# A change to a kernel

A Trainium2 kernel in raw Bass. Each change is traced through the code before it is run; then its result is given, and at the end why.

## The inputs

From the reference program:

~~~python
D_MODEL = 1024
BATCH = 1
SEQ = 256
DEPTH = 2
EPS = 1e-6
D_MIX = D_MODEL
LRU_WIDTH = D_MIX // 2
LRU_BLOCKS = 8
LRU_BLOCK_W = LRU_WIDTH // LRU_BLOCKS
LRU_C = 8.0
CONV_W = 4
N_HEADS = 8
QK_NOPE = 64
QK_ROPE = 32
V_HEAD = 64
Q_LORA = 256
KV_LORA = 128
ROPE_THETA = 10000.0
Q_BLOCK = 128
IN_SPLITS = (LRU_WIDTH, 2 * LRU_WIDTH, 2 * LRU_WIDTH + Q_LORA,
             2 * LRU_WIDTH + Q_LORA + KV_LORA)
IN_COLS = 2 * LRU_WIDTH + Q_LORA + KV_LORA + QK_ROPE
D_FF_DENSE = 2816
N_EXPERTS = 8
TOP_K = 2
D_FF_EXPERT = 1792
N_DENSE = (DEPTH + 1) // 2
N_MOE = DEPTH // 2
kernel_name = "hymba_rglru_mla_moe_trunk"
_drawn_inputs = setup_inputs
def setup_inputs(seed: int = 0) -> dict:
    key = jax.random.key(seed)
    ks = jax.random.split(key, 32)
    f32 = jnp.float32
    def nrm(k, shape, fan_in):
        return jax.random.normal(k, shape, f32) * (fan_in ** -0.5)
    def gain(k, shape):
        return 1.0 + 0.02 * jax.random.normal(k, shape, f32)
    def bias(k, shape):
        return 0.02 * jax.random.normal(k, shape, f32)
    u = jax.random.uniform(ks[10], (DEPTH, LRU_WIDTH), f32, minval=0.9, maxval=0.999)
    a0 = u ** (1.0 / LRU_C)
    lru_lambda = jnp.log(a0) - jnp.log1p(-a0)
    return {
        "x": jax.random.normal(ks[0], (BATCH, SEQ, D_MODEL), f32),
        "positions": jnp.broadcast_to(jnp.arange(SEQ, dtype=jnp.int32), (BATCH, SEQ)),
        "norm_mix": gain(ks[1], (DEPTH, D_MODEL)),
        "w_in": nrm(ks[2], (DEPTH, D_MODEL, IN_COLS), D_MODEL),
        "conv_w": nrm(ks[3], (DEPTH, CONV_W, LRU_WIDTH), CONV_W),
        "conv_b": bias(ks[4], (DEPTH, LRU_WIDTH)),
        "lru_wa": nrm(ks[5], (DEPTH, LRU_BLOCKS, LRU_BLOCK_W, LRU_BLOCK_W), LRU_BLOCK_W),
        "lru_ba": bias(ks[6], (DEPTH, LRU_BLOCKS, LRU_BLOCK_W)),
        "lru_wx": nrm(ks[7], (DEPTH, LRU_BLOCKS, LRU_BLOCK_W, LRU_BLOCK_W), LRU_BLOCK_W),
        "lru_bx": bias(ks[8], (DEPTH, LRU_BLOCKS, LRU_BLOCK_W)),
        "lru_lambda": lru_lambda,
        "q_norm": gain(ks[11], (DEPTH, Q_LORA)),
        "w_uq": nrm(ks[12], (DEPTH, Q_LORA, N_HEADS * (QK_NOPE + QK_ROPE)), Q_LORA),
        "kv_norm": gain(ks[13], (DEPTH, KV_LORA)),
        "w_ukv": nrm(ks[14], (DEPTH, KV_LORA, N_HEADS * (QK_NOPE + V_HEAD)), KV_LORA),
        "w_out": nrm(ks[15], (DEPTH, D_MIX, D_MODEL), D_MIX),
        "norm_ffn": gain(ks[16], (DEPTH, D_MODEL)),
        "dense_w_gate": nrm(ks[17], (N_DENSE, D_MODEL, D_FF_DENSE), D_MODEL),
        "dense_w_up": nrm(ks[18], (N_DENSE, D_MODEL, D_FF_DENSE), D_MODEL),
        "dense_w_down": nrm(ks[19], (N_DENSE, D_FF_DENSE, D_MODEL), D_FF_DENSE),
        "router_w": nrm(ks[20], (N_MOE, D_MODEL, N_EXPERTS), D_MODEL),
        "expert_w_gate": nrm(ks[21], (N_MOE, N_EXPERTS, D_MODEL, D_FF_EXPERT), D_MODEL),
        "expert_w_up": nrm(ks[22], (N_MOE, N_EXPERTS, D_MODEL, D_FF_EXPERT), D_MODEL),
        "expert_w_down": nrm(ks[23], (N_MOE, N_EXPERTS, D_FF_EXPERT, D_MODEL), D_FF_EXPERT),
        "norm_final": gain(ks[24], (D_MODEL,)),
    }
def setup_inputs(seed=0):
    import zlib
    import numpy as np
    out = dict(_drawn_inputs(seed))
    spreads = {}
    factors = {'lru_ba': 21.452, 'lru_bx': 8.0, 'q_norm': 5.045, 'kv_norm': 3.364, 'norm_final': 8.116}
    for name, (base, spread) in spreads.items():
        noise = np.random.default_rng([zlib.crc32(name.encode()), seed]).standard_normal(out[name].shape)
        drawn = base * np.exp(spread * noise) if base else spread * noise
        out[name] = __import__('jax').numpy.asarray(drawn.astype(out[name].dtype))
    for name, factor in factors.items():
        out[name] = (out[name] * factor).astype(out[name].dtype)
    return out
~~~

## The kernel

This version passes the check below. Parts that the changes do not touch are left out, as marked.

~~~python
import math
from contextlib import ExitStack
import numpy as np
import concourse.bass as bass
from concourse import mybir
P = 128
F32, F32R, I32, U32 = mybir.dt.float32, mybir.dt.float32r, mybir.dt.int32, mybir.dt.uint32
ALU = mybir.AluOpType
ACT = mybir.ActivationFunctionType
AX = mybir.AxisListType.X
EPS = 1e-6
CONV_W = 4
# ... lines 13 to 15 left out
HALF = QK_ROPE // 2
ROPE_THETA = 10000.0
TOP_K = 2
# ... lines 19 to 21 left out
CHUNK = 2048
FW = 256
MASKED = -1e30
def trunk(nc, x, positions, norm_mix, w_in, conv_w, conv_b, lru_wa, lru_ba, lru_wx, lru_bx,
          lru_lambda, q_norm, w_uq, kv_norm, w_ukv, w_out, norm_ffn, dense_w_gate, dense_w_up,
          dense_w_down, router_w, expert_w_gate, expert_w_up, expert_w_down, norm_final, out):
    DEPTH, D, IN_COLS = w_in.shape
    SEQ = x.shape[1]
    NB = SEQ // P
    KT = D // P
    LW = conv_w.shape[2]
    LT = LW // P
    QL, KVL = w_uq.shape[1], w_ukv.shape[1]
    CT = (QL + KVL) // P
    ZT = IN_COLS - 2 * LW
    E = expert_w_gate.shape[1]
# ... lines 38 to 43 stand in the diff
        order = []
        for s in range(units + 2):
            if s < units:
                order += [("gu", s, 0), ("gu", s, 1)]
# ... lines 48 to 50 left out
    DENSE_ORDER = ffn_order(DENSE_UNITS)
    EXPERT_ORDER = ffn_order(UNITS)
    FIRST = {("mix", 0): 0, ("dense", 0): MIX_CHUNKS,
             ("mix", 1): MIX_CHUNKS + len(DENSE_ORDER)}
    EXPERT0 = FIRST["mix", 1] + MIX_CHUNKS
    PER_JOB = len(EXPERT_ORDER)
    assert PER_JOB % RAW == 0 and PER_JOB % SPLIT == 0
    DENSE_U = DENSE_UNITS * NB
    SLOTS = 3
    ctx = ExitStack()
    with ctx:
        def sb(name, shape, dt=F32):
            return ctx.enter_context(nc.sbuf_tensor(name, shape, dt))
        def sem(name):
            return ctx.enter_context(nc.semaphore(name))
# ... lines 66 to 68 left out
        xs = sb("xs", [P, NB, D])
        xn = sb("xn", [P, NB, D])
        act_hi = sb("act_hi", [P, KT, SEQ], F32R)
        act_lo = sb("act_lo", [P, KT, SEQ], F32R)
        sm_hi = sb("sm_hi", [P, SLOTS, NB, FW], F32R)
# ... lines 74 to 83 stand in the diff
        ts = sb("ts", [P, LT, SEQ])
        kcat = sb("kcat", [P, NB, N_HEADS, QK])
        vv = sb("vv", [P, NB, N_HEADS, V_HEAD])
        cn = tr[:, 0:CT, :].rearrange("p t n -> p (t n)").rearrange("p (b n) -> p b n", b=NB)
        qcat = xn[:, :, 0:N_HEADS * QK].rearrange("p b (h d) -> p b h d", h=N_HEADS)
        qkT = sb("qkT", [QK, 2, 2 * SEQ])
        pr = sb("pr", [P, 2, 3 * P])
        pT = sb("pT", [P, 2, 3 * P])
        rope_a = ts[:, 0, :].rearrange("p (h d) -> p h d", h=N_HEADS)
# ... lines 93 to 98 stand in the diff
        prm = sb("prm", [P, 102])
        lru_c = sb("lru_c", [P, 3, DEPTH * LT])
        pos_i = sb("pos_i", [P, NB], I32)
# ... lines 102 to 104 left out
        turn = yg[:, 1, 0:2 * NB * HALF].rearrange("p (w b n) -> p w b n", w=2, b=NB)
# ... lines 106 to 115 left out
        nmx = sb("nmx", [P, 2, 2])
        rs = sb("rs", [P, 2, 2])
        ri = sb("ri", [P, 2, 2])
# ... lines 119 to 143 stand in the diff
        landed = [sem(f"landed{i}") for i in range(RAW)]
        hi_made, lo_made = sem("hi_made"), sem("lo_made")
        used = sem("used")
        x_in, rows_in, pos_in, rw_in, wout_s = sem("x_in"), sem("rows_in"), sem("pos_in"), sem("rw_in"), sem("stored")
        bd_in, grow_in = sem("bd_in"), sem("grow_in")
        bd_zero, consts = sem("bd_zero"), sem("consts")
        prm_t, prm_r = sem("prm_t"), sem("prm_r")
        lam_e, lru_r = sem("lam_e"), sem("lru_r")
        angle_r, trig_r = sem("angle_r"), sem("trig_r")
        ss_r, rstd_r, xn_a, xn_v = sem("ss_r"), sem("rstd_r"), sem("xn_a"), sem("xn_v")
        nT, nT_hi, nT_lo = sem("nT"), sem("nT_hi"), sem("nT_lo")
        xl_r, yg_r = sem("xl_r"), sem("yg_r")
        zss_r, zrstd_r, cn_r, kr_r, kr_c = sem("zss_r"), sem("zrstd_r"), sem("cn_r"), sem("kr_r"), sem("kr_c")
        cT, cT_hi, cT_lo = sem("cT"), sem("cT_hi"), sem("cT_lo")
        q_c, q_r, k_a, k_v = sem("q_c"), sem("q_r"), sem("k_a"), sem("k_v")
        xc_r, gate_p, gate_t = sem("xc_r"), sem("gate_p"), sem("gate_t")
        sq_r, gin_r, gth_r, gg_r, iw_r = sem("sq_r"), sem("gin_r"), sem("gth_r"), sem("gg_r"), sem("iw_r")
        lru_o, lru_hi, lru_lo = sem("lru_o"), sem("lru_hi"), sem("lru_lo")
        qkT_p, qkT_r, s_p, s_r, p_r, pn_r, pT_p, pT_r, o_p, o_hi, o_lo = (
            sem("qkT_p"), sem("qkT_r"), sem("s_p"), sem("s_r"), sem("p_r"), sem("pn_r"), sem("pT_p"),
            sem("pT_r"), sem("o_p"), sem("o_hi"), sem("o_lo"))
        mix_r = sem("mix_r")
        gu_p, sg_r, hid_r, hT_p, hT_hi, hT_lo = (
            sem("gu_p"), sem("sg_r"), sem("hid_r"), sem("hT_p"), sem("hT_hi"), sem("hT_lo"))
        y_r = sem("y_r")
# ... lines 169 to 178 stand in the diff
            n = [0]
            def step(*ins):
                n[0] += 1
                ins[-1].then_inc(s, 1)
                eng.wait_ge(s, n[0])
# ... lines 184 to 190 left out
        def nth(first, c, i=0):
            return first + c + i * PER_JOB
# ... lines 193 to 203 left out
        def load_ffn(eng, order, first, gate, up, down, i=0):
            g, u = by_tile(gate), by_tile(up)
            d = down.rearrange("(s p j) n -> s p (j n)", p=P, j=2)
            for c, (kind, s, k) in enumerate(order):
                r = raw[:, raw_slot(first, c), :]
                eng.wait_ge(lo_made, nth(first, c, i) - RAW + 1)
# ... lines 210 to 212 left out
                        eng.dma_start(dst[:, :, w, :], src[:, 4 * k:4 * k + 4, s * FW:(s + 1) * FW]
                                      ).then_inc(landed[raw_slot(first, c)], 16)
                else:
# ... lines 216 to 224 stand in the diff
                if s >= 2:
                    chunk(c)
                    c += 1
                if s + 1 < units:
                    chunk(c)
                    c += 1
                if s >= 1:
                    turned(s - 1)
                if s + 1 < units:
# ... lines 234 to 239 stand in the diff
                    if b < nb - 1:
                        act.wait_ge(gu_p, s + 1)
                    else:
                        act.wait_ge(used, gu_done(s))
                    o = b if nb == 2 else s % 2
                    act.activation(sg[:, o, :], bank[4 + o][:, 0:FW], ACT.Silu).then_inc(sg_r, 1)
            def turned(s):
                for b in range(nb):
                    act.wait_ge(hT_p, u0 + nb * s + b + 1)
                    o = b if nb == 2 else s % 2
                    act.activation(sm_hi[:, s % SLOTS, b, :], bank[6 + o][:, 0:FW], ACT.Copy).then_inc(hT_hi, 1)
            return finish, turned
        def vec_unit_ops(dve, nb, u0):
            def finish(s):
                for b in range(nb):
                    dve.wait_ge(sg_r, u0 + nb * s + b + 1)
                    o = b if nb == 2 else s % 2
                    dve.tensor_tensor(hid[:, o, :], sg[:, o, :], bank[4 + o][:, FW:2 * FW], ALU.mult).then_inc(hid_r, 1)
            def turned(s):
                for b in range(nb):
                    dve.wait_ge(hT_hi, u0 + nb * s + b + 1)
                    o = b if nb == 2 else s % 2
                    dve.tensor_tensor(sm_lo[:, s % SLOTS, b, :], bank[6 + o][:, 0:FW],
                                      sm_hi[:, s % SLOTS, b, :].bitcast(F32), ALU.subtract).then_inc(hT_lo, 1)
            return finish, turned
        block = ctx.enter_context(nc.Block())
        @block.sync
        def _(sp):
# ... lines 268 to 283 left out
            def load_mix(l):
                first = FIRST["mix", l]
                for c, (wd, k, src) in enumerate(mix_sources(l)):
# ... lines 287 to 290 left out
                    for j in range(2):
                        ks, ns = ((slice(j * k // 2, (j + 1) * k // 2), slice(0, wd)) if k > 1 else
                                  (slice(0, 1), slice(j * wd // 2, (j + 1) * wd // 2)))
                        sp.dma_start(dst[:, ks, ns], src[:, ks, ns]).then_inc(landed[s], 16)
# ... lines 295 to 299 left out
            sp.wait_ge(bd_zero, 1)
            load_gates(0)
            load_mix(0)
            sp.wait_ge(gate_p, 1)
# ... lines 304 to 306 left out
            def job(i, e):
                load_ffn(sp, EXPERT_ORDER, EXPERT0, *(w[0, bass.ds(e, 1)].rearrange("o a b -> (o a) b")
                                                      for w in (expert_w_gate, expert_w_up, expert_w_down)), i=i)
# ... lines 310 to 318 stand in the diff
                sp.wait_ge(out_r, b + 1)
                sp.dma_start(out[0, b * P:(b + 1) * P, :], xn[:, b, :]).then_inc(wout_s, 16)
            sp.wait_ge(wout_s, 16 * NB)
        @block.gpsimd
        def _(pool):
# ... lines 324 to 330 left out
            pool.affine_select(out=ident[:], in_=ident[:], compare_op=ALU.not_equal, fill=1.0, base=0,
                               pattern=[[-1, P]], channel_multiplier=1)
# ... lines 333 to 336 left out
            pool.iota(i8[:], pattern=[[1, E]], base=0, channel_multiplier=0,
                      allow_small_or_imprecise_dtypes=True).then_inc(consts, 1)
# ... lines 339 to 342 left out
            for l in range(DEPTH):
# ... lines 344 to 359 left out
                pool.tensor_tensor(gg[:], gg[:], yg[:], ALU.mult).then_inc(gg_r, 1)
# ... lines 361 to 365 left out
            pool.wait_ge(lru_o, DEPTH)
            pool.dma_start(rw.rearrange("p (k e) -> p k e", k=KT), router_w[0].rearrange("(k p) e -> p k e", p=P)).then_inc(rw_in, 16)
            pool.dma_start(grow, norm_ffn[1].partition_broadcast(P)).then_inc(grow_in, 16)
            step(pool.memset(before, 1.0))
# ... lines 370 to 379 stand in the diff
        def _(act):
            step = stepper(act, a_ch)
            def hi(first, c, width=CHUNK, i=0):
                act.wait_ge(landed[raw_slot(first, c)], 32 * raw_turn(first, c, i))
                if isinstance(i, int) and i == 0 and first + c < SPLIT:
                    pass
                else:
                    act.wait_ge(used, nth(first, c, i) - SPLIT + 1)
                act.activation(w_hi[:, split_slot(first, c), 0:width], raw[:, raw_slot(first, c), 0:width],
                               ACT.Copy).then_inc(hi_made, 1)
# ... lines 390 to 395 left out
            def norm_split(k, gain0):
                for j in range(4):
                    act.wait_ge(nT, 4 * k + j + 1)
                    for t in range(2):
                        kt = 2 * j + t
                        ins = act.activation(act_hi[:, kt, :], bank[4 * (k % 2) + j][:, t * SEQ:(t + 1) * SEQ], ACT.Copy,
                                             scale=prm[:, gain0 + kt:gain0 + kt + 1])
# ... lines 403 to 410 left out
            for l in range(DEPTH):
# ... lines 412 to 458 left out
                for t in range(LT):
# ... lines 460 to 462 left out
                    ins = act.activation(tb[:, t, :], bank[4 + t // 2][:, (t % 2) * SEQ:(t % 2 + 1) * SEQ], ACT.Tanh,
                                         scale=0.5, bias=lru_c[:, 2, c:c + 1])
# ... lines 465 to 511 left out
                act.activation(act_hi[:, 0:LT, :], ts[:], ACT.Copy).then_inc(lru_hi, 1)
# ... lines 513 to 517 left out
                if l == 0:
                    f0 = FIRST["dense", 0]
# ... lines 520 to 555 stand in the diff
            step = stepper(dve, v_ch)
            def lo(first, c, width=CHUNK, i=0):
                s = split_slot(first, c)
                dve.wait_ge(hi_made, nth(first, c, i) + 1)
                dve.tensor_tensor(w_lo[:, s, 0:width], raw[:, raw_slot(first, c), 0:width],
                                  w_hi[:, s, 0:width].bitcast(F32), ALU.subtract).then_inc(lo_made, 1)
            def norm(k):
                dve.wait_ge(rstd_r, k + 1)
                dve.tensor_scalar(xn[:, 1, :], xs[:, 1, :], rstd[:, 1:2], None, ALU.mult).then_inc(xn_v, 1)
            def norm_split(k, gain0):
                for j in range(4):
                    dve.wait_ge(nT_hi, 4 * k + j + 1)
                    for t in range(2):
                        kt = 2 * j + t
# ... lines 570 to 612 left out
            for l in range(DEPTH):
# ... lines 614 to 728 left out
                dve.tensor_tensor(act_lo[:, 0:LT, :], ts[:], act_hi[:, 0:LT, :].bitcast(F32), ALU.subtract).then_inc(lru_lo, 1)
# ... lines 730 to 738 left out
                if l == 0:
                    f0 = FIRST["dense", 0]
# ... lines 741 to 747 stand in the diff
                            ins = dve.tensor_tensor(xs[:, b, 512 * j:512 * j + 512], xs[:, b, 512 * j:512 * j + 512], bank[2 * b + j][:], ALU.add)
                    ins.then_inc(y_r, 1)
# ... lines 750 to 755 stand in the diff
                ins = dve.max(top[:, b, :], lg[:, b, :])
            step(ins)
            dve.tensor_tensor(dif[:].unsqueeze(2), top[:, :, 0:1], top[:, :, 1:2], ALU.subtract).then_inc(lg_r, 1)
# ... lines 759 to 762 left out
            for b in range(NB):
                for k in range(TOP_K):
# ... lines 765 to 832 stand in the diff
            dve.wait_ge(xn_a, 2 * DEPTH + 1)
            for b in range(NB):
                dve.tensor_tensor(xn[:, b, :], xn[:, b, :], grow, ALU.mult).then_inc(out_r, 1)
        @block.tensor
        def _(pe):
            def chunk(first, c, i=0):
                pe.wait_ge(lo_made, nth(first, c, i) + 1)
                return split_slot(first, c)
# ... lines 841 to 844 left out
            def ffn_products(nb, units, order, first, u0, i):
                y0 = 0 if nb == 2 else 2
                def gate_up(s):
                    for b in range(nb):
                        if nb == 2 and s:
                            pe.wait_ge(hid_r, u0 + nb * (s - 1) + b + 1)
                        if nb == 1 and s != 1:
                            pe.wait_ge(hid_r, u0 + max(s - 1, 0))
                    for k in range(2):
                        c = order.index(("gu", s, k))
                        sl = chunk(first, c, i)
                        for b in range(nb):
                            o = bank[4 + (b if nb == 2 else s % 2)]
                            m = slice(b * P, (b + 1) * P)
                            for kk in range(4):
                                kt = 4 * k + kk
                                n = slice(kk * 2 * FW, (kk + 1) * 2 * FW)
                                ins = three(o[:], act_hi[:, kt, m], act_lo[:, kt, m], w_hi[:, sl, n], w_lo[:, sl, n],
                                            start=(kt == 0), stop=(kt == KT - 1))
                            if b == nb - 1:
                                ins.then_inc(used, 1)
                            elif k == 1:
                                ins.then_inc(gu_p, 1)
                def turn(s):
                    for b in range(nb):
                        u = u0 + nb * s + b
                        o = b if nb == 2 else s % 2
                        pe.wait_ge(hid_r, u + 1)
                        if nb == 2 and s:
                            pe.wait_ge(hT_lo, u - nb + 1)
                        if nb == 1 and s != 1:
                            pe.wait_ge(hT_lo, u0 + max(s - 1, 0))
                        h = hid[:, o, :].rearrange("p (n j) -> p j n", j=2)
                        for j in range(2):
                            ins = pe.transpose(bank[6 + o][:, j * P:(j + 1) * P], h[:, j, :], ident[:])
                        ins.then_inc(hT_p, 1)
                def down(s):
                    sl = chunk(first, order.index(("down", s, 0)), i)
                    for b in range(nb):
                        pe.wait_ge(hT_lo, u0 + nb * s + b + 1)
                        for j in range(2):
                            m = slice(j * P, (j + 1) * P)
                            for n in range(2):
                                w = slice(j * D + 512 * n, j * D + 512 * (n + 1))
                                ins = three(bank[y0 + 2 * b + n][:], sm_hi[:, s % SLOTS, b, m], sm_lo[:, s % SLOTS, b, m],
# ... lines 890 to 902 stand in the diff
                for kt in range(KT):
                    for b in range(NB):
                        c = (kt % 2) * SEQ + b * P
# ... lines 906 to 908 left out
            pe.wait_ge(consts, 1)
            pe.wait_ge(rows_in, 16 * 9)
            pe.transpose(bank[0][:, 0:102], rows, ident[0:102, 0:102]).then_inc(prm_t, 1)
            pe.wait_ge(prm_r, 1)
            for l in range(DEPTH):
# ... lines 914 to 916 left out
                for w in range(2):
                    for k in range(2):
# ... lines 919 to 922 left out
                        for kk in range(4):
                            kt = 4 * k + kk
# ... lines 925 to 930 left out
                for k in range(2):
# ... lines 932 to 934 left out
                    for kk in range(4):
                        kt = 4 * k + kk
# ... lines 937 to 1028 left out
                for c in range(4):
# ... lines 1030 to 1032 left out
                    for kk in range(2):
                        kt = 2 * c + kk
                        for b in range(NB):
                            for j in range(2):
                                m, n = slice(b * P, (b + 1) * P), slice(kk * D + 512 * j, kk * D + 512 * (j + 1))
                                ins = three(bank[2 * b + j][:], act_hi[:, kt, m], act_lo[:, kt, m], w_hi[:, s, n], w_lo[:, s, n],
                                            start=(kt == 0), stop=(kt == KT - 1))
                    ins.then_inc(used, 1)
# ... lines 1041 to 1047 stand in the diff
                for kt in range(KT):
                    ins = three(bank[0][:, b * E:(b + 1) * E], act_hi[:, kt, m], act_lo[:, kt, m], rw_hi[:, kt * E:(kt + 1) * E], rw_lo[:, kt * E:(kt + 1) * E],
                                start=(kt == 0), stop=(kt == KT - 1))
            ins.then_inc(lg_p, 1)
            pe.wait_ge(pick_r, 1)
            pe.wait_ge(consts, 2)
            pe.matmul(bank[1][:, 0:E], before, pick[:, 0, :], start=True, stop=True)
            pe.matmul(bank[1][:, E:2 * E], before, pick[:, 1, :], start=True, stop=False)
            pe.matmul(bank[1][:, E:2 * E], ones, pick[:, 0, :], start=False, stop=True)
# ... lines 1057 to 1089 stand in the diff
        'norm_final']
def kernel(**inputs):
    import concourse.bacc as _bacc
# ... lines 1093 to 1102 left out
~~~

## The check

Each version is built for the chip and then run in the instruction-level simulator with its race detector on. The run must end, and the outputs must be finite and agree with the reference within bounds. A version can fail by a data race, a semaphore race, a deadlock, NaN or inf, wrong values, a read of memory that it has not written, or a refusal by the build. The simulator fills memory that was never written with NaN and refuses most reads of bytes that still belong to an earlier tile.

## Change 1, to the kernel above

~~~diff
--- before.py
+++ after.py
@@ -38,6 +38,8 @@
     DENSE_UNITS = dense_w_gate.shape[2] // FW
     UNITS = expert_w_gate.shape[3] // FW
     SCALE = 1.0 / math.sqrt(QK)
+    MORE = (NB * P * TOP_K) // (P + 1)
+    JOBS = E + MORE
     assert NB == 2 and DEPTH == 2 and KT == 8 and LT == 4 and UNITS == 7 and SEQ == 256
     MIX_CHUNKS = 12
     def ffn_order(units):
@@ -74,10 +76,11 @@
         sm_lo = sb("sm_lo", [P, SLOTS, NB, FW], F32R)
         c_hi = sm_hi[:, :, 0, :]
         c_lo = sm_lo[:, :, 0, :]
-        xl = sb("xl", [P, LT, CONV_W - 1 + SEQ])
         xc = sb("xc", [P, LT, SEQ])
         yg = sb("yg", [P, LT, SEQ])
         gg = sb("gg", [P, LT, SEQ])
+        mixer_base = nc.sbuf_base
+        xl = sb("xl", [P, LT, CONV_W - 1 + SEQ])
         ta = sb("ta", [P, LT, SEQ])
         tb = sb("tb", [P, LT, SEQ])
         tr = sb("tr", [P, LT, SEQ])
@@ -93,6 +96,7 @@
         rope_b = ts[:, 1, :].rearrange("p (h d) -> p h d", h=N_HEADS)
         kr = sb("kr", [P, NB, QK_ROPE])
         gate_bd = sb("gate_bd", [P, 2, LT, P])
+        mixer_end = nc.sbuf_base
         ident = sb("ident", [P, P])
         mask = sb("mask", [P, 3 * P])
         rows = yg[0:102, 3, 0:P]
@@ -119,25 +123,34 @@
         grow = xc[:, :, :].rearrange("p t n -> p (t n)")
         sg = yg[:, 0:2, :]
         hid = yg[:, 2:4, :]
-        ysb = tr[:, :, :].rearrange("p t n -> p (t n)")
-        sel_s = ta[:, 0, :].rearrange("p (b n) -> p b n", b=NB)
-        sel_g = ta[:, 1, :].rearrange("p (b n) -> p b n", b=NB)
-        sel_t = ta[:, 2, :].rearrange("p (b n) -> p b n", b=NB)
+        expert_at = [mixer_base]
+        def over(name, shape, dt=F32R):
+            at = (expert_at[0] + 31) // 32 * 32
+            expert_at[0] = at + 4 * int(np.prod(shape[1:]))
+            assert expert_at[0] <= mixer_end
+            return nc.alloc_sbuf_tensor_at(name, shape, dt, offset=at)
+        xg_hi, xg_lo = over("xg_hi", [P, NB, D]), over("xg_lo", [P, NB, D])
+        y_hi, y_lo = over("y_hi", [P, D]), over("y_lo", [P, D])
+        sel = over("sel", [P, NB, P])
+        sel_t = over("sel_t", [P, NB, P])
+        xgain = over("xgain", [P, NB, D], F32)
+        wide = over("wide", [P, 2, MORE, NB, E], F32)
+        cur = over("cur", [P, 2, NB], F32)
+        ygate = over("ygate", [P, 1], F32)
         before = gg[:, 0, 0:P]
         ones = gg[:, 0, P:2 * P]
         slot = gg[:, 1, 0:P]
-        slot2 = gg[:, 1, P:2 * P]
         rw = gg[:, 3, 0:KT * E]
         rw_hi, rw_lo = (w[:, 0, 1, 0:KT * E] for w in (sm_hi, sm_lo))
         lg, top, topi, topf = (gg[:, 2, 16 * k:16 * k + 16].rearrange("p (b e) -> p b e", b=NB) for k in range(4))
         topi = topi.bitcast(U32)
         oh = gg[:, 2, 64:64 + 2 * NB * E].rearrange("p (k b e) -> p k b e", k=2, b=NB)
-        pick, gates, place = (gg[:, 3, 64 + 16 * k:80 + 16 * k].rearrange("p (b e) -> p b e", b=NB) for k in range(3))
+        pick = gg[:, 3, 64:80].rearrange("p (b e) -> p b e", b=NB)
+        gates, place = (gg[:, 3, 80 + NB * JOBS * k:80 + NB * JOBS * (k + 1)].rearrange("p (b e) -> p b e", b=NB) for k in range(2))
         i8 = sb("i8", [P, E])
         dif = sb("dif", [P, NB])
         tw = sb("tw", [P, 2, NB])
-        cur = sb("cur", [P, 2, NB])
-        jb = gg[0:1, 3, 128:128 + 4 * E].rearrange("p (k e) -> p k e", k=4)
+        jb = gg[:, 3, 160:160 + 8 * E].rearrange("p (k e) -> p k e", k=8)
         jf = sb("jf", [1, 4])
         jobs = sb("jobs", [1, 4], I32)
         bank = [ctx.enter_context(nc.psum_tensor(f"bank{i}", [P, 512], F32)) for i in range(8)]
@@ -169,10 +182,9 @@
         rw_h, rw_r, lg_p, lg_r, tw_r, pick_r, place_p, jobs_r, xg_r = (
             sem("rw_h"), sem("rw_r"), sem("lg_p"), sem("lg_r"), sem("tw_r"), sem("pick_r"),
             sem("place_p"), sem("jobs_r"), sem("xg_r"))
-        cur_r = sem("cur_r")
-        sel_r, xg_p, xg_hi, xg_lo, sT_p, sT_r, ye_r, sc_p, sc_r = (
-            sem("sel_r"), sem("xg_p"), sem("xg_hi"), sem("xg_lo"), sem("sT_p"), sem("sT_r"),
-            sem("ye_r"), sem("sc_p"), sem("sc_r"))
+        sel_r, xT_p, xT_hi, xT_lo, sT_p, sT_r, yg_hi, yg_lo, sc_p, sc_r, xg_h, xg_l, cur_r = (
+            sem("sel_r"), sem("xT_p"), sem("xT_hi"), sem("xT_lo"), sem("sT_p"), sem("sT_r"),
+            sem("yg_hi"), sem("yg_lo"), sem("sc_p"), sem("sc_r"), sem("xg_h"), sem("xg_l"), sem("cur_r"))
         out_r = sem("out_r")
         a_ch, v_ch, g_ch = sem("scalar_step"), sem("vector_step"), sem("pool_step")
         def stepper(eng, s):
@@ -216,9 +228,9 @@
                     for j in range(2):
                         h = slice(j * CHUNK // 2, (j + 1) * CHUNK // 2)
                         eng.dma_start(r[:, h], d[s][:, h]).then_inc(landed[raw_slot(first, c)], 16)
-        def ffn(ops, units, chunk, ahead):
+        def ffn(ops, units, chunk):
             finish, turned = ops
-            c = ahead
+            c = 2
             for s in range(units + 1):
                 if s >= 1:
                     finish(s - 1)
@@ -234,6 +246,37 @@
                     chunk(c)
                     c += 1
             chunk(c)
+        def job_start(ops, chunk, outputs, scattered):
+            finish, turned = ops
+            chunk(1)
+            outputs()
+            chunk(2)
+            chunk(3)
+            finish(0)
+            chunk(4)
+            chunk(5)
+            turned(0)
+            finish(1)
+            chunk(6)
+            scattered()
+        def job_rest(ops, chunk, matrix, gathered, next_chunk):
+            finish, turned = ops
+            chunk(7)
+            turned(1)
+            chunk(8)
+            for s in range(3, UNITS):
+                finish(s - 1)
+                chunk(3 * s)
+                chunk(3 * s + 1)
+                turned(s - 1)
+                if s == UNITS - 1:
+                    finish(s)
+                if s == 4:
+                    matrix()
+                chunk(3 * s + 2)
+            next_chunk()
+            turned(UNITS - 1)
+            gathered()
         def act_unit_ops(act, nb, u0, gu_done):
             def finish(s):
                 for b in range(nb):
@@ -310,9 +353,9 @@
             with sp.Fori(0, E) as i:
                 job(i, i)
             sp.wait_ge(jobs_r, 1)
-            more = sp.value_load(jobs[0:1, 0:1], min_val=0, max_val=3)
-            with sp.If(more > 0):
-                with sp.Fori(E, E + more) as i:
+            last = sp.value_load(jobs[0:1, 0:1], min_val=E - 1, max_val=E - 1 + MORE)
+            with sp.If(last > E - 1):
+                with sp.Fori(E, last + 1) as i:
                     e = sp.value_load(jobs[0:1, bass.ds(i - (E - 1), 1)], min_val=0, max_val=E - 1)
                     job(i, e)
             for b in range(NB):
@@ -370,10 +413,14 @@
             pool.affine_select(out=before, in_=before, compare_op=ALU.is_gt, fill=0.0, base=0,
                                pattern=[[1, P]], channel_multiplier=-1)
             pool.memset(ones, 1.0)
-            pool.iota(slot, pattern=[[1, P]], base=0, channel_multiplier=0, allow_small_or_imprecise_dtypes=True)
-            pool.iota(slot2, pattern=[[1, P]], base=P, channel_multiplier=0,
+            pool.iota(slot, pattern=[[1, P]], base=0, channel_multiplier=0,
                       allow_small_or_imprecise_dtypes=True).then_inc(consts, 1)
-            pool.wait_ge(xg_r, 1)
+            pool.wait_ge(xn_a, 2 * DEPTH)
+            pool.wait_ge(xn_v, 2 * DEPTH)
+            pool.wait_ge(grow_in, 16)
+            step(pool.tensor_tensor(xgain[:, 0, :], xn[:, 0, :], grow, ALU.mult))
+            step(pool.tensor_tensor(xgain[:, 1, :], xn[:, 1, :], grow, ALU.mult))
+            pool.nop().then_inc(xg_r, 1)
             pool.dma_start(grow, norm_final.partition_broadcast(P)).then_inc(grow_in, 16)
             rms(2 * DEPTH)
         @block.scalar
@@ -520,36 +567,53 @@
                     hi(f0, 0)
                     hi(f0, 1)
                     norm_split(1, 16)
-                    ffn(act_unit_ops(act, NB, 0, lambda s: nth(f0, DENSE_ORDER.index(("gu", s, 1))) + 1), DENSE_UNITS, lambda c: hi(f0, c), 2)
+                    ffn(act_unit_ops(act, NB, 0, lambda s: nth(f0, DENSE_ORDER.index(("gu", s, 1))) + 1), DENSE_UNITS, lambda c: hi(f0, c))
                 else:
                     act.wait_ge(rw_in, 16)
                     act.activation(rw_hi, rw, ACT.Copy).then_inc(rw_h, 1)
                     norm_split(3, 24)
+                    hi(EXPERT0, 0)
+                    hi(EXPERT0, 1)
+                    hi(EXPERT0, 2)
                     act.wait_ge(lg_r, 1)
                     act.activation(tw[:, 0, :], dif[:], ACT.Tanh, scale=0.5).then_inc(tw_r, 1)
-            def job(i):
-                hi(EXPERT0, 0, i=i)
-                hi(EXPERT0, 1, i=i)
-                act.wait_ge(xg_p, i + 1)
-                for j in range(2):
-                    ins = act.activation(act_hi[:, 4 * j:4 * j + 4, 0:P],
-                                         bank[j][:].rearrange("p (k n) -> p k n", k=4), ACT.Copy)
-                ins.then_inc(xg_hi, 1)
-                act.wait_ge(sT_p, i + 1)
-                act.activation(sel_t, bank[7][:, 0:NB * P].rearrange("p (b n) -> p b n", b=NB), ACT.Copy).then_inc(sT_r, 1)
-                ffn(act_unit_ops(act, 1, DENSE_U + UNITS * i, lambda s: nth(EXPERT0, EXPERT_ORDER.index(("gu", s, 1)), i) + 1), UNITS, lambda c: hi(EXPERT0, c, i=i), 2)
+                    act.wait_ge(xg_r, 1)
+                    act.activation(xg_hi[:], xgain[:], ACT.Copy).then_inc(xg_h, 1)
+            def unit_ops(j):
+                return act_unit_ops(act, 1, DENSE_U + UNITS * j,
+                                    lambda s: nth(EXPERT0, EXPERT_ORDER.index(("gu", s, 1)), j) + 1)
+            def gathered(j):
+                act.wait_ge(xT_p, j + 1)
+                for k in range(2):
+                    ins = act.activation(act_hi[:, 4 * k:4 * k + 4, 0:P],
+                                         bank[k][:].rearrange("p (k n) -> p k n", k=4), ACT.Copy)
+                ins.then_inc(xT_hi, 1)
+            def outputs(i):
                 act.wait_ge(used, nth(EXPERT0, PER_JOB, i))
-                for j in range(2):
-                    ins = act.activation(ysb[:, 512 * j:512 * j + 512], bank[2 + j][:], ACT.Copy)
-                ins.then_inc(ye_r, 1)
-            with act.Fori(0, E) as i:
-                job(i)
+                for k in range(2):
+                    ins = act.activation(y_hi[:, 512 * k:512 * k + 512], bank[2 + k][:], ACT.Copy, scale=ygate[:, 0:1])
+                ins.then_inc(yg_hi, 1)
+            def matrix(j):
+                act.wait_ge(sT_p, j + 1)
+                act.wait_ge(sc_p, j)
+                act.activation(ygate[:], bank[6][:, 2 * P:2 * P + 1], ACT.Copy)
+                act.activation(sel_t[:], bank[7][:, NB * P:2 * NB * P].rearrange("p (b n) -> p b n", b=NB),
+                               ACT.Copy).then_inc(sT_r, 1)
+            def job(i, more):
+                job_rest(unit_ops(i), lambda c: hi(EXPERT0, c, i=i), lambda: None,
+                         lambda: gathered(i + 1) if more else None,
+                         lambda: hi(EXPERT0, 0, i=i + 1) if more else None)
+                if more:
+                    job_start(unit_ops(i + 1), lambda c: hi(EXPERT0, c, i=i + 1), lambda: outputs(i), lambda: matrix(i + 1))
+            gathered(0)
+            job_start(unit_ops(0), lambda c: hi(EXPERT0, c) if c > 2 else None, lambda: None, lambda: matrix(0))
             act.wait_ge(jobs_r, 1)
-            more = act.value_load(jobs[0:1, 0:1], min_val=0, max_val=3)
-            with act.If(more > 0):
-                with act.Fori(E, E + more) as i:
-                    job(i)
-            act.wait_ge(sc_r, (E + more) * 4)
+            last = act.value_load(jobs[0:1, 0:1], min_val=E - 1, max_val=E - 1 + MORE)
+            with act.Fori(0, last) as i:
+                job(i, True)
+            job(last, False)
+            outputs(last)
+            act.wait_ge(sc_r, last + 1)
             norm(2 * DEPTH)
         @block.vector
         def _(dve):
@@ -741,7 +805,7 @@
                     lo(f0, 0)
                     lo(f0, 1)
                     norm_split(1, 16)
-                    ffn(vec_unit_ops(dve, NB, 0), DENSE_UNITS, lambda c: lo(f0, c), 2)
+                    ffn(vec_unit_ops(dve, NB, 0), DENSE_UNITS, lambda c: lo(f0, c))
                     dve.wait_ge(used, FIRST["mix", 1])
                     for b in range(NB):
                         for j in range(2):
@@ -750,6 +814,7 @@
             dve.wait_ge(rw_h, 1)
             dve.tensor_tensor(rw_lo, rw, rw_hi.bitcast(F32), ALU.subtract).then_inc(rw_r, 1)
             norm_split(3, 24)
+            lo(EXPERT0, 0)
             dve.wait_ge(lg_p, 1)
             step(dve.tensor_copy(lg, bank[0][:, 0:NB * E].rearrange("p (b e) -> p b e", b=NB)))
             for b in range(NB):
@@ -765,68 +830,97 @@
                     ins = dve.tensor_scalar(oh[:, k, b, :], i8[:], topf[:, b, k:k + 1], None, ALU.is_equal)
             step(ins)
             dve.tensor_tensor(pick, oh[:, 0], oh[:, 1], ALU.add).then_inc(pick_r, 1)
+            lo(EXPERT0, 1)
             dve.wait_ge(tw_r, 1)
             dve.tensor_scalar(tw[:, 1, :], tw[:, 0, :], -0.5, 0.5, ALU.mult, ALU.add).then_inc(tw_r, 1)
             dve.wait_ge(tw_r, 2)
             step(dve.tensor_scalar(tw[:, 0, :], tw[:, 0, :], 0.5, 0.5, ALU.mult, ALU.add))
             for b in range(NB):
-                ins = dve.tensor_scalar(gates[:, b, :], oh[:, 0, b, :], tw[:, 0, b:b + 1], None, ALU.mult)
+                ins = dve.tensor_scalar(gates[:, b, 0:E], oh[:, 0, b, :], tw[:, 0, b:b + 1], None, ALU.mult)
             step(ins)
             for b in range(NB):
-                ins = dve.scalar_tensor_tensor(out=gates[:, b, :], in0=oh[:, 1, b, :], scalar=tw[:, 1, b:b + 1], in1=gates[:, b, :],
+                ins = dve.scalar_tensor_tensor(out=gates[:, b, 0:E], in0=oh[:, 1, b, :], scalar=tw[:, 1, b:b + 1], in1=gates[:, b, 0:E],
                                                op0=ALU.mult, op1=ALU.add)
             step(ins)
+            lo(EXPERT0, 2)
             dve.wait_ge(place_p, 1)
-            step(dve.scalar_tensor_tensor(out=place, in0=bank[1][:, 0:NB * E].rearrange("p (b e) -> p b e", b=NB), scalar=1.0,
-                                          in1=pick, op0=ALU.add, op1=ALU.mult))
-            step(dve.tensor_scalar(place, place, -1.0, None, ALU.add))
-            over, upto, idx, hit = (jb[:, k, :] for k in range(4))
-            step(dve.tensor_scalar(over, bank[1][0:1, NB * E:(NB + 1) * E], P + 0.5, None, ALU.is_gt))
+            step(dve.scalar_tensor_tensor(out=place[:, :, 0:E], in0=bank[1][:, 0:NB * E].rearrange("p (b e) -> p b e", b=NB),
+                                          scalar=1.0, in1=pick, op0=ALU.add, op1=ALU.mult))
+            step(dve.tensor_scalar(place[:, :, 0:E], place[:, :, 0:E], -1.0, None, ALU.add))
+            def matrix(j):
+                if not isinstance(j, int):
+                    dve.wait_ge(sT_p, j)
+                for b in range(NB):
+                    dve.tensor_copy(cur[:, 0, b:b + 1], place[:, b, bass.ds(j, 1)])
+                    ins = dve.tensor_copy(cur[:, 1, b:b + 1], gates[:, b, bass.ds(j, 1)])
+                ins.then_inc(cur_r, 1)
+                dve.wait_ge(cur_r, j + 1)
+                for b in range(NB):
+                    ins = dve.tensor_scalar(sel[:, b, :], slot, cur[:, 0, b:b + 1], None, ALU.is_equal)
+                ins.then_inc(sel_r, 1)
+            dve.wait_ge(consts, 2)
+            matrix(0)
+            dve.wait_ge(xg_h, 1)
+            dve.tensor_tensor(xg_lo[:], xgain[:], xg_hi[:].bitcast(F32), ALU.subtract).then_inc(xg_l, 1)
+            over, upto = (jb[:, k, :] for k in range(2))
+            hit = [jb[:, 2 + j, :] for j in range(MORE)]
+            step(dve.tensor_scalar(over, bank[1][:, NB * E:(NB + 1) * E], P + 0.5, None, ALU.is_gt))
             step(dve.tensor_tensor_scan(upto, over, over, 0.0, ALU.add, ALU.max))
-            step(dve.memset(jf[:], 0.0))
-            step(dve.tensor_copy(jf[:, 0:1], upto[:, E - 1:E]))
-            for j in range(3):
-                step(dve.tensor_scalar(idx, upto, float(j + 1), None, ALU.is_equal))
-                step(dve.tensor_tensor(idx, idx, over, ALU.mult))
-                step(dve.tensor_tensor(hit, idx, i8[0:1, :], ALU.mult))
-                step(dve.tensor_reduce(jf[:, j + 1:j + 2], hit, AX, ALU.add))
+            for j in range(MORE):
+                ins = dve.scalar_tensor_tensor(out=hit[j], in0=upto, scalar=float(j + 1), in1=over, op0=ALU.is_equal, op1=ALU.mult)
+            step(ins)
+            dve.tensor_scalar(jf[:, 0:1], upto[0:1, E - 1:E], float(E - 1), None, ALU.add)
+            for j in range(MORE):
+                ins = dve.tensor_tensor(jb[0:1, 5 + j, :], hit[j][0:1], i8[0:1, :], ALU.mult)
+            step(ins)
+            step(dve.tensor_reduce(jf[:, 1:1 + MORE], jb[0:1, 5:5 + MORE, :], AX, ALU.add))
             dve.tensor_copy(jobs[:], jf[:]).then_inc(jobs_r, 1)
-            dve.wait_ge(grow_in, 16)
-            for b in range(NB):
-                ins = dve.tensor_tensor(xn[:, b, :], xn[:, b, :], grow, ALU.mult)
-            ins.then_inc(xg_r, 1)
-            def job(i, e, slots):
-                for b in range(NB):
-                    dve.tensor_copy(cur[:, 0, b:b + 1], place[:, b, bass.ds(e, 1)])
-                    ins = dve.tensor_copy(cur[:, 1, b:b + 1], gates[:, b, bass.ds(e, 1)])
-                ins.then_inc(cur_r, 1)
-                dve.wait_ge(cur_r, i + 1)
-                for b in range(NB):
-                    dve.tensor_scalar(sel_s[:, b, :], slots, cur[:, 0, b:b + 1], None, ALU.is_equal)
-                    ins = dve.tensor_scalar(sel_g[:, b, :], slots, cur[:, 0, b:b + 1], cur[:, 1, b:b + 1], ALU.is_equal, ALU.mult)
-                ins.then_inc(sel_r, 1)
-                lo(EXPERT0, 0, i=i)
-                lo(EXPERT0, 1, i=i)
-                dve.wait_ge(xg_hi, i + 1)
-                for j in range(2):
-                    a = slice(4 * j, 4 * j + 4)
-                    ins = dve.tensor_tensor(act_lo[:, a, 0:P], bank[j][:].rearrange("p (k n) -> p k n", k=4),
+            for j in range(MORE):
+                for b in range(NB):
+                    dve.scalar_tensor_tensor(out=wide[:, 0, j, b, :], in0=place[:, b, 0:E], scalar=1.0 - P, in1=hit[j], op0=ALU.add, op1=ALU.mult)
+                    ins = dve.tensor_tensor(wide[:, 1, j, b, :], gates[:, b, 0:E], hit[j], ALU.mult)
+            step(ins)
+            for j in range(MORE):
+                dve.tensor_reduce(place[:, :, E + j], wide[:, 0, j], AX, ALU.add)
+                ins = dve.tensor_reduce(gates[:, :, E + j], wide[:, 1, j], AX, ALU.add)
+            step(ins)
+            step(dve.tensor_scalar(place[:, :, E:E + MORE], place[:, :, E:E + MORE], -1.0, None, ALU.add))
+            def gathered(j):
+                dve.wait_ge(xT_hi, j + 1)
+                for k in range(2):
+                    a = slice(4 * k, 4 * k + 4)
+                    ins = dve.tensor_tensor(act_lo[:, a, 0:P], bank[k][:].rearrange("p (k n) -> p k n", k=4),
                                             act_hi[:, a, 0:P].bitcast(F32), ALU.subtract)
-                ins.then_inc(xg_lo, 1)
-                ffn(vec_unit_ops(dve, 1, DENSE_U + UNITS * i), UNITS, lambda c: lo(EXPERT0, c, i=i), 2)
-                for b in range(NB):
+                ins.then_inc(xT_lo, 1)
+            def outputs(i):
+                dve.wait_ge(yg_hi, i + 1)
+                for k in range(2):
+                    w = slice(512 * k, 512 * k + 512)
+                    ins = dve.scalar_tensor_tensor(out=y_lo[:, w], in0=bank[2 + k][:], scalar=ygate[:, 0:1],
+                                                   in1=y_hi[:, w].bitcast(F32), op0=ALU.mult, op1=ALU.subtract)
+                ins.then_inc(yg_lo, 1)
+            def add(i):
+                dve.wait_ge(sc_p, i + 1)
+                for b in (1, 0):
                     for j in range(2):
-                        dve.wait_ge(sc_p, 4 * i + 2 * b + j + 1)
-                        dve.tensor_tensor(xs[:, b, 512 * j:512 * j + 512], xs[:, b, 512 * j:512 * j + 512], bank[j][:],
-                                          ALU.add).then_inc(sc_r, 1)
-            dve.wait_ge(consts, 2)
-            with dve.Fori(0, E) as i:
-                job(i, i, slot)
-            more = dve.value_load(jobs[0:1, 0:1], min_val=0, max_val=3)
-            with dve.If(more > 0):
-                with dve.Fori(E, E + more) as i:
-                    e = dve.value_load(jobs[0:1, bass.ds(i - (E - 1), 1)], min_val=0, max_val=E - 1)
-                    job(i, e, slot2)
+                        ins = dve.tensor_tensor(xs[:, b, 512 * j:512 * j + 512], xs[:, b, 512 * j:512 * j + 512],
+                                                bank[2 * b + j][:], ALU.add)
+                ins.then_inc(sc_r, 1)
+            def job(i, more):
+                job_rest(vec_unit_ops(dve, 1, DENSE_U + UNITS * i), lambda c: lo(EXPERT0, c, i=i),
+                         lambda: matrix(i + 1) if more else None, lambda: gathered(i + 1) if more else None,
+                         lambda: lo(EXPERT0, 0, i=i + 1) if more else None)
+                if more:
+                    job_start(vec_unit_ops(dve, 1, DENSE_U + UNITS * (i + 1)), lambda c: lo(EXPERT0, c, i=i + 1),
+                              lambda: outputs(i), lambda: add(i))
+            gathered(0)
+            job_start(vec_unit_ops(dve, 1, DENSE_U), lambda c: lo(EXPERT0, c) if c > 2 else None, lambda: None, lambda: None)
+            last = dve.value_load(jobs[0:1, 0:1], min_val=E - 1, max_val=E - 1 + MORE)
+            with dve.Fori(0, last) as i:
+                job(i, True)
+            job(last, False)
+            outputs(last)
+            add(last)
             norm(2 * DEPTH)
             dve.wait_ge(grow_in, 32)
             dve.wait_ge(xn_v, 2 * DEPTH + 1)
@@ -890,13 +984,7 @@
                                             w_hi[:, sl, w], w_lo[:, sl, w], start=(s == 0 and j == 0),
                                             stop=(s == units - 1 and j == 1))
                     ins.then_inc(used, 1)
-                for s in range(units + 2):
-                    if s < units:
-                        gate_up(s)
-                    if 1 <= s <= units:
-                        turn(s - 1)
-                    if s >= 2:
-                        down(s - 2)
+                return gate_up, turn, down
             def norm_turn(k):
                 pe.wait_ge(xn_a, k + 1)
                 pe.wait_ge(xn_v, k + 1)
@@ -1041,7 +1129,14 @@
                 norm_turn(2 * l + 1)
                 pe.wait_ge(nT_lo, 8 * l + 8)
                 if l == 0:
-                    ffn_products(NB, DENSE_UNITS, DENSE_ORDER, FIRST["dense", 0], 0, 0)
+                    gate_up, turn, down = ffn_products(NB, DENSE_UNITS, DENSE_ORDER, FIRST["dense", 0], 0, 0)
+                    for s in range(DENSE_UNITS + 2):
+                        if s < DENSE_UNITS:
+                            gate_up(s)
+                        if 1 <= s <= DENSE_UNITS:
+                            turn(s - 1)
+                        if s >= 2:
+                            down(s - 2)
             pe.wait_ge(rw_r, 1)
             for b in range(NB):
                 m = slice(b * P, (b + 1) * P)
@@ -1057,33 +1152,62 @@
             for b in range(NB):
                 ins = pe.matmul(bank[1][:, 2 * E:3 * E], ones, pick[:, b, :], start=(b == 0), stop=(b == NB - 1))
             ins.then_inc(place_p, 1)
-            pe.wait_ge(xg_r, 1)
-            def job(i):
-                pe.wait_ge(sel_r, i + 1)
+            def products(j):
+                return ffn_products(1, UNITS, EXPERT_ORDER, EXPERT0, DENSE_U + UNITS * j, j)
+            def gather(j):
+                pe.wait_ge(sel_r, j + 1)
                 for kt in range(KT):
+                    f = slice(kt * P, (kt + 1) * P)
                     for b in range(NB):
-                        ins = pe.matmul(bank[kt // 4][:, (kt % 4) * P:(kt % 4 + 1) * P], xn[:, b, kt * P:(kt + 1) * P],
-                                        sel_s[:, b, :], start=(b == 0), stop=(b == NB - 1))
-                ins.then_inc(xg_p, 1)
-                for b in range(NB):
-                    ins = pe.transpose(bank[7][:, b * P:(b + 1) * P], sel_g[:, b, :], ident[:])
+                        for x_part in (xg_hi, xg_lo):
+                            ins = pe.matmul(bank[kt // 4][:, (kt % 4) * P:(kt % 4 + 1) * P], x_part[:, b, f], sel[:, b, :],
+                                            start=(b == 0 and x_part is xg_hi), stop=(b == NB - 1 and x_part is xg_lo))
+                ins.then_inc(xT_p, 1)
+            def scatter(i):
+                pe.wait_ge(yg_lo, i + 1)
+                for b in (1, 0):
+                    for j in range(2):
+                        w = slice(512 * j, 512 * (j + 1))
+                        pe.matmul(bank[2 * b + j][:], sel_t[:, b, :], y_lo[:, w], start=True, stop=False)
+                        ins = pe.matmul(bank[2 * b + j][:], sel_t[:, b, :], y_hi[:, w], start=False, stop=True)
+                ins.then_inc(sc_p, 1)
+            def job_begin(j):
+                gate_up, turn, down = products(j)
+                pe.wait_ge(xT_lo, j + 1)
+                gate_up(0)
+                gate_up(1)
+                for b in range(NB):
+                    pe.transpose(bank[7][:, (NB + b) * P:(NB + b + 1) * P], sel[:, b, :].bitcast(F32), ident[:])
+                for b in range(NB):
+                    ins = pe.matmul(bank[6][:, 2 * P:2 * P + 1], sel[:, b, :].bitcast(F32), cur[:, 1, b:b + 1],
+                                    start=(b == 0), stop=(b == NB - 1))
                 ins.then_inc(sT_p, 1)
-                pe.wait_ge(xg_lo, i + 1)
-                pe.wait_ge(sT_r, i + 1)
-                ffn_products(1, UNITS, EXPERT_ORDER, EXPERT0, DENSE_U + UNITS * i, i)
-                pe.wait_ge(ye_r, i + 1)
-                for b in range(NB):
-                    for j in range(2):
-                        if b:
-                            pe.wait_ge(sc_r, 4 * i + j + 1)
-                        pe.matmul(bank[j][:], sel_t[:, b, :], ysb[:, 512 * j:512 * (j + 1)], start=True, stop=True).then_inc(sc_p, 1)
-            with pe.Fori(0, E) as i:
-                job(i)
+                turn(0)
+            def job(i, more):
+                gate_up, turn, down = products(i)
+                for s in range(2, UNITS):
+                    gate_up(s)
+                    turn(s - 1)
+                    if s == 2:
+                        pe.wait_ge(sc_r, i)
+                        pe.wait_ge(sT_r, i + 1)
+                    down(s - 2)
+                if more:
+                    gather(i + 1)
+                turn(UNITS - 1)
+                down(UNITS - 2)
+                down(UNITS - 1)
+                if more:
+                    job_begin(i + 1)
+                scatter(i)
+            pe.wait_ge(xg_l, 1)
+            gather(0)
+            job_begin(0)
             pe.wait_ge(jobs_r, 1)
-            more = pe.value_load(jobs[0:1, 0:1], min_val=0, max_val=3)
-            with pe.If(more > 0):
-                with pe.Fori(E, E + more) as i:
-                    job(i)
+            last = pe.value_load(jobs[0:1, 0:1], min_val=E - 1, max_val=E - 1 + MORE)
+            with pe.Fori(0, last) as i:
+                job(i, True)
+            job(last, False)
 _INS = ['x', 'positions', 'norm_mix', 'w_in', 'conv_w', 'conv_b', 'lru_wa', 'lru_ba', 'lru_wx', 'lru_bx',
         'lru_lambda', 'q_norm', 'w_uq', 'kv_norm', 'w_ukv', 'w_out', 'norm_ffn', 'dense_w_gate',
         'dense_w_up', 'dense_w_down', 'router_w', 'expert_w_gate', 'expert_w_up', 'expert_w_down',
~~~

### Trace

1. The hunks, in order.
 - `MORE = (NB*P*TOP_K)//(P+1)` = 512//129 = 3; `JOBS` = 11.
 - `xl` moves below `mixer_base`; `mixer_end` follows `gate_bd`.
 - `ysb`, `sel_s`, `sel_g` go; `over(...)` places xg_hi/lo, y_hi/lo, sel, sel_t, xgain, wide, cur, ygate over mixer memory.
 - gg row 3 is re-cut: pick, gates, place, jb.
 - Semaphores: xT_*, yg_*, xg_h/l are new.
 - `ffn` loses `ahead`; `job_start`/`job_rest` are added.
 - SP: the job count becomes `last`.
 - Pool: `xgain`, then the `grow` reload.
 - ACT, DVE and PE: software pipeline, loop 0..last-1, epilogue.

2. Space of the overlay. Bytes per partition: xg_hi 8192, xg_lo 8192, y_hi 4096, y_lo 4096, sel 1024, sel_t 1024, xgain 8192, wide 2·3·2·8·4 = 384, cur 16 (padded to 32), ygate 4: about 35.2 KB. Region: xl 4·259·4 = 4144, ta, tb, tr and ts 4096 each, kcat 2·8·96·4 = 6144, vv 4096, qkT 4096, pr 3072, pT 3072, kr 256, gate_bd 4096: about 45 KB (tr and ts have their 4 KB). It fits, and the `assert expert_at[0] <= mixer_end` holds. SBUF growth is negative, as `cur` leaves its own allocation.

3. Gg row 3 holds 256 floats. rw 0..63; pick 64..79; gates 80..101; place 102..123; jb 160..223. No overlap. jb k=8: over 0, upto 1, hit 2..4, products 5..7. `jb[0:1, 5:8]` is a legal reduce to `jf[:,1:4]`, shape [1,3]; jf is [1,4]. All four words are written: column 0 by tensor_scalar, 1..3 by the reduce. `hit` uses all 128 partitions; `ones` broadcasts the sum there, so `bank[1][:, 2E:3E]` is full. `upto` = tensor_tensor_scan with add and max, as before on one partition: running count, since over is 0/1.

4. Aliasing of names: `over` is a function at top and `over, upto = ...` inside the vector function makes `over` local there; no call of the function occurs inside dve. `xg_hi` and `xg_lo` were semaphores; now buffers, and the semaphore line binds xT_hi, xT_lo instead. `yg_hi`, `yg_lo` semaphores versus buffers `y_hi`. `sel_t` buffer. `yg` the buffer stands. No clash.

5. Early writes into the overlay against mixer readers. xgain is written by pool after `xn_a` ≥ 4, `xn_v` ≥ 4 and `grow_in` ≥ 16, which are layer 1's second norm. All mixer readers (PE reading qkT, pT, gate_bd, vv) precede the layer-1 residual and therefore that norm. Is Pool itself ordered to those? Norm 3 rests on DVE's xs update, which rests on PE `used` for w_out, itself after everything. ACT's and DVE's mixer reads are in the same chain. `sel` is written by DVE after `place_p`, later still. Does anything use ta/tr later, such as `rms` scratch? Pool's `rms(2*DEPTH)` lines are left out; in `rms` the scratch buffer is unseen. Change 1's Pool calls `rms(2 * DEPTH)` as before, after grow. Old code had ysb over tr and sel over ta live through jobs, so scratch there would only matter after all jobs; the wait inside is on unseen lines.

6. That unseen wait matters. `sc_r` formerly reached (E+more)*4; now last+1. What does `rms` wait on? ACT's `norm(2*DEPTH)` needs rstd_r. The printed act line `act.wait_ge(sc_r, last + 1)` precedes norm on ACT; ACT probably computes squares in that omitted `norm`, with `ss_r`. Pool's `rms` could do only the arithmetic on `ss`. The deciding lines are not shown and are unaltered, so nothing is claimed.

7. Pool's `grow` reload: it overwrites `grow` after both xgain products have finished, since `step` waits on each. Then `pool.nop().then_inc(xg_r, 1)`. A nop is a sequencer instruction, and the Trainium skill states that a nop's increment says nothing of completion of engine work in flight. Here `step` has already waited for both products through `g_ch`, so the increment follows completion. ACT waits `xg_r` ≥ 1 and reads xgain, ordered through Pool's own wait. Closed. Later xn is overwritten in the final norm; Pool's read ended long before.

8. xgain contains xn·grow; old xg_r on DVE multiplied xn in place. Final norm writes xn anew from xs; its multiply by `grow` waits 32. `grow_in` at DVE ≥ 32: two DMAs on one semaphore, but the second is issued after the wait for 16. Fine.

9. `hi(EXPERT0, 0..2)` by ACT before the jobs; `lo(EXPERT0,0)`, 1, 2 by DVE. Chunk order: EXPERT_ORDER = gu0,gu0 | gu1,gu1 | then s=2: gu2,gu2, down0 | ... with the units+2 loop: positions 0..3 then 4,5,6(down0), 7,8,9(down1), 10,11,12(down2), 13,14,15(down3), 16,17,18(down4), 19(down5), 20(down6): 21 chunks = PER_JOB. job_start: chunks 1..6; job_rest: 7, 8, then s=3..6: 9,10,11 | 12,13,14 | 15,16,17 | 18,19,20. All of 0..20, with 0 from next_chunk. For job 0 the `c > 2` guard skips 1 and 2. Correct.

10. Can the chunk order stall? `hi` of c waits `used` ≥ nth − SPLIT + 1, and SPLIT divides 21 with RAW dividing too, so each is 3, 7, 21 or 1; three initial hi's without PE progress point to SPLIT ≥ 3. Take SPLIT = 3. hi(3) needs used of chunk 0 (index 0 of the job). PE order: gather(0), gate_up(0) uses 0,1; gate_up(1) uses 2,3. ACT at job 0: gathered(0), then chunk(3) waits chunk 0's use: PE gate_up(0) needs xT_lo 1, DVE gathered(0). Fine. finish(0) waits gate_up(0) done. chunk(4) waits use of 1; chunk(5) waits use of 2, which is in gate_up(1). turned(0) waits hT_p: PE emits it after transposes, job_begin: gate_up(1) needs chunk 3. finish(1) waits chunk 3 used. chunk(6) waits 3 used. matrix(0) waits sT_p 1. Fine.

11. Order on DVE in job 0: finish(0) after chunk 3, chunks 4 and 5, turned(0), finish(1), chunk 6. PE gate_up(1) with nb=1 and s=1 waits no hid; gate_up(0) waits hid_r ≥ u0. turn(0) waits hid_r u0+1. Good. Then job: gate_up(2) (chunks 4,5) waits hid_r u0+1; turn(1) waits hid u0+2, down(0) chunk 6, waits hT_lo u0+1. ACT: chunk 7 waits use of 4; turned(1) waits hT_p; chunk 8 waits use of 5; s=3: finish(2) waits use of 5; chunk 9 waits use of 6 (down0): PE down(0) waits sc_r ≥ 0 and sT_r ≥ 1, signalled by matrix(0). Fine. chunk 10 waits 7, PE gate_up(3) uses 7,8; turned(2): turn(2). OK.

12. Tail, s=6: finish(5), chunk 18 waits use of 15 (down3), chunk 19 waits 16, turned(5), finish(6), chunk 20 waits use of 17. PE at s=6: gate_up(6) chunks 16,17; turn(5); down(4) chunk 18; then gather(1); turn(6); down(5) 19; down(6) 20. next_chunk waits use of 18: after s=6. turned(6): turn(6) follows gather, which waits sel_r 2 from DVE matrix(1) at s=4, issued earlier. OK. turn(6) waits hT_lo u0+5: turned(4). Good. gathered(1): ACT reads banks 0,1 after xT_p 2, writes act_hi while PE's downs read sm only; gate_ups finished. Good. The gather precedes turn(6) on PE in order, and PE's act_hi reads by gate_up(6) complete before the gather's matmul in program order. Good.

13. job_start(1): chunk(1) waits use of 19; outputs(0) waits used of 21: down(6) chunk 20. y banks 2,3. chunk(2) waits 20. PE job_begin(1) runs with banks 4,5 for gate_up, 7 for the transposes, 6 for ygate. Then scatter(0) to banks 3..0 waits yg_lo. Banks 0,1: gathered(1) reads ended (xT_lo 2 waited by job_begin). Banks 2,3: y_lo reads done. Scatter of b=1 to banks 2,3, b=0 to 0,1. `add` then sc_r; next down(0) waits sc_r ≥ i+1; next gather at i+2 after that wait. Good.

14. Do the bank 7 and 6 accesses collide? turn(s): nb=1 uses bank 6+s%2, columns 0..255. Matrix(j): bank 7 columns 256..511 and bank 6 column 256, written by PE in job_begin after gate_up(1) of job j. Readers then active: the last turned of job j−1 is turned(6), bank 6: PE wrote turn(6) and down(6) waited its hT_lo, so the read is over; turned(5) bank 7 likewise. ACT/DVE read bank 6 in turned(0) and ACT reads it for ygate in matrix; PE issues turn(0) into bank 6 right after the ygate matmul. ACT's matrix waits sT_p and, later in its stream, comes after turned(0). In the meantime PE goes on: scatter(i−1), then gate_up(2), turn(1) into bank 7!ACT reads bank 7 in `matrix` only after `finish(1)`, whereas `turn(1)` waits only for `hid_r` and the `sT_r` wait follows it on PE. So ACT's read of bank 7 columns 256.. and PE's write to columns 0..255 are unordered. The Trainium skill says that two engines in one bank and quadrant collide even at disjoint columns. This is a candidate, at bank level.

15. Are there overlaps by byte, in particular around the first gather? `place_p` leaves counts in bank 1 columns 0..23. DVE reads columns 0..15 for `place`, with `step`. Then come `matrix(0)` (`sel_r` = 1), then `xg_lo` with `.then_inc(xg_l, 1)`, and only then
 `step(dve.tensor_scalar(over, bank[1][:, NB * E:(NB + 1) * E], P + 0.5, ...))`, a read of bank 1 columns 16..23, partitions 0..127.
 PE: `pe.wait_ge(xg_l, 1)`, `gather(0)` with `pe.wait_ge(sel_r, 1)`. Both are met before the `over` read is issued. gather writes bank `kt // 4`: kt 0..3 to bank 0 (16 matmuls), then kt = 4 writes bank 1 columns 0..127, covering 16..23.
 Is there any other wait? `jobs_r`, which follows the `over` read, is waited for by PE only after `job_begin(0)`. Before the change PE waited `xg_r`, incremented by DVE after `jobs_r`, so the removed wait carried this order. Nothing replaces it. DVE would probably finish first in time, since 16 matmuls stand between, but no semaphore orders the pair.

16. Remaining places. `matrix(i+1)` overwrites sel and cur after `sT_p` ≥ i+1, past gather(i) and the transposes. ygate is rewritten after `sc_p` ≥ i+1, past both outputs readers. place columns E+j: (p + 1 − 128)·hit summed, minus 1, gives p − 128, right for the second slot block. Loop ends: last = 7 + more gives last + 1 jobs on ACT, DVE and PE and on SP. These close.

17. Weighing: no deadlock, space or value fault was found. The unordered pair on bank 1 in step 15 shares actual bytes and is met first, before the bank 7 pair of step 14. The forecast is that the race detector reports a data race in PSUM between PE's first gather and DVE's `over` read.

Verdict before the run: it fails with a data race (chance of passing: 12 in 100).

### Result

The version failed with a data race.

~~~text
PsumBankConflict: PSUM bank conflict (core 0): PE WRITE(bank1) and the earlier DVE READ(bank1) both use PSUM bank 1, partitions 0-31, and nothing orders them: the earlier instruction is DVE instruction #472 and engine PE is only synchronized with DVE instructions through #471.
Prior Instruction I-2544 : DVE TensorScalarPtr out=[dt.float32@gg_set+928:[[1024, 128], [1, 8]]] in=[dt.float32@bank1_set+16:[[512, 128], [1, 8]], 128.5] op0=AluOpType.is_gt reverse0=False op1=AluOpType.bypass reverse1=False apply_transpose=False is_tensor_scalar_addr=False is_scalar_tensor_tensor=False is_tensor_tensor_scan=False negate_second_output=False  update:S[vector_step]++1
Current Instruction I-5114 :  PE Matmult out=[dt.float32@bank1_set:[[512, 128], [1, 128]]] in=[dt.float32r@sel_53_set:[[256, 128], [1, 128]], dt.float32r@xg_hi_49_set+512:[[2048, 128], [1, 128]]] start_tensor_calc=True stop_tensor_calc=False tile_size=(128, 128) tile_position=(0, 0) 
~~~

## Trying a fix

Step 15 found it: DVE #472 is the `over` read of bank 1, PE is synchronized only through #471, `xg_l`. The read must precede that increment. Step 14's bank 7 pair, and ACT's ygate read beside DVE's `turned(0)` in bank 6, need waits too.

~~~diff
--- before.py
+++ after.py
@@ -597,4 +597,5 @@
                 act.wait_ge(sT_p, j + 1)
                 act.wait_ge(sc_p, j)
+                act.wait_ge(hT_lo, DENSE_U + UNITS * j + 1)
                 act.activation(ygate[:], bank[6][:, 2 * P:2 * P + 1], ACT.Copy)
                 act.activation(sel_t[:], bank[7][:, NB * P:2 * NB * P].rearrange("p (b n) -> p b n", b=NB),
@@ -861,9 +862,9 @@
             dve.wait_ge(consts, 2)
             matrix(0)
-            dve.wait_ge(xg_h, 1)
-            dve.tensor_tensor(xg_lo[:], xgain[:], xg_hi[:].bitcast(F32), ALU.subtract).then_inc(xg_l, 1)
             over, upto = (jb[:, k, :] for k in range(2))
             hit = [jb[:, 2 + j, :] for j in range(MORE)]
             step(dve.tensor_scalar(over, bank[1][:, NB * E:(NB + 1) * E], P + 0.5, None, ALU.is_gt))
+            dve.wait_ge(xg_h, 1)
+            dve.tensor_tensor(xg_lo[:], xgain[:], xg_hi[:].bitcast(F32), ALU.subtract).then_inc(xg_l, 1)
             step(dve.tensor_tensor_scan(upto, over, over, 0.0, ALU.add, ALU.max))
             for j in range(MORE):
@@ -1188,8 +1189,8 @@
                 for s in range(2, UNITS):
                     gate_up(s)
-                    turn(s - 1)
                     if s == 2:
                         pe.wait_ge(sc_r, i)
                         pe.wait_ge(sT_r, i + 1)
+                    turn(s - 1)
                     down(s - 2)
                 if more:
~~~

`step` completes the `over` read before `xg_l`, so `gather(0)` follows it. `turn(1)` now follows ACT's bank 7 read, and the `hT_lo` wait puts ACT's bank 6 read after DVE's. No cycle appears: `turned(0)`, chunk 6 and `scatter` need nothing from `turn(1)`. No space or count changes. The left-out final norm lines and a fault later in the pipeline remain the main risk. Chance of passing: 79 in 100.

The patched version passed the check.

The run confirms that the three edits together pass, without a chip run; none was tested alone. Issuing the `over` read first cures the reported pair, and moving the `sT_r` wait cures step 14's pair. Moving `sc_r` too makes `turn(1)` wait for the previous job's `add`, giving up that overlap without need for bank 7. That ACT's `hT_lo` wait is needed, and that no cycle forms, lean on left-out `RAW`, `SPLIT` and load lines.

## Why change 1 failed

The deciding rule is in the Trainium skill's PSUM page: two engines on one bank and quadrant need a semaphore order, whichever columns they touch. Before the change, PE waited for `xg_r`, which DVE raised after `jobs_r`, and so after the `over` read. The chip does not arbitrate: a collision raises an error and mostly corrupts the reader. Whether it would strike here is open, since 16 bank 0 matmuls come first (not run).

The trace in hindsight. Step 15 decided it, with the right pair, columns and removed wait. The sizes of the region in step 2 sum to 45360 bytes against 35236 used, and `over` in step 3 falls at 3·256 + 160 = 928, as the message prints.

Steps 5 and 6 leaned on unseen mixer and `rms` lines. Steps 9 to 13 leaned on left-out lines of `ffn_order` and on the guess SPLIT = 3.

Step 14's bank 7 doubt was sound in the failing code: `turn(1)` waits for `hid_r` while the `sT_r` wait follows it. It named both readers of bank 6 but did not flag ACT's ygate read against DVE's `turned(0)`, the pair for which the `hT_lo` wait was added. The failing run stopped before it could show the bank 7 pair. The patched version lacks the bank 7 pair, since `pe.wait_ge(sT_r, i + 1)` now stands before `turn(s - 1)` at s == 2.

To carry over. When a change replaces one late "ready" semaphore with earlier, finer ones, list every access the consumer engine's old wait covered. Check that the increment that releases a writer of a PSUM bank is ordered after every such access to that bank, by the engine's own order or by a semaphore.
